# A change to a kernel

A Trainium2 kernel in raw Bass. Each change is traced through the code before it is run; then its result is given, and at the end why.

## The inputs

From the reference program:

~~~python
D_MODEL = 1024
BATCH = 1
SEQ = 512
DEPTH = 2
CHUNK = 64
N_META = 16
BLOCK_Q = 128
EPS = 1e-6
SB_HEADS = 8
SB_HEAD_DIM = D_MODEL // 16
SB_WIDTH = SB_HEADS * SB_HEAD_DIM
CONV_CH = D_MODEL // 2
CONV_K = 3
IN_COLS = 3 * SB_WIDTH + 3 * CONV_CH
POOL_WINDOWS = (2, 4, 8, 16)
POOL_CH = D_MODEL // len(POOL_WINDOWS)
PEER_HEADS = 8
PEER_NKEYS = 128
PEER_N = PEER_NKEYS * PEER_NKEYS
PEER_TOPK = 16
PEER_HALF = 128
PEER_TOKEN_BLOCK = 128
N_EVEN = (DEPTH + 1) // 2
N_ODD = DEPTH // 2
kernel_name = 'hybrid_stickbreak_conv_pool_peer_encoder'
_drawn_inputs = setup_inputs
def setup_inputs(seed: int = 0) -> dict:
    key = jax.random.key(seed)
    ks = jax.random.split(key, 16)
    f32 = jnp.float32
    nrm = lambda k, shape, scale: jax.random.normal(k, shape, f32) * scale
    gain = lambda k, shape: 1.0 + 0.02 * jax.random.normal(k, shape, f32)
    return {
        'x': nrm(ks[0], (BATCH, SEQ, D_MODEL), 1.0),
        'meta_tokens': nrm(ks[1], (N_META, D_MODEL), 1.0),
        'even_norm_g': gain(ks[2], (N_EVEN, D_MODEL)),
        'even_w_in': nrm(ks[3], (N_EVEN, D_MODEL, IN_COLS), D_MODEL ** -0.5),
        'even_q_norm_g': gain(ks[4], (N_EVEN, SB_HEAD_DIM)),
        'even_k_norm_g': gain(ks[5], (N_EVEN, SB_HEAD_DIM)),
        'even_conv_w': nrm(ks[6], (N_EVEN, CONV_K, CONV_CH), CONV_K ** -0.5),
        'even_w_out': nrm(ks[7], (N_EVEN, SB_WIDTH + CONV_CH, D_MODEL), (SB_WIDTH + CONV_CH) ** -0.5),
        'odd_norm_g': gain(ks[8], (N_ODD, D_MODEL)),
        'odd_pool_w': nrm(ks[9], (N_ODD, len(POOL_WINDOWS), POOL_CH, POOL_CH), POOL_CH ** -0.5),
        'odd_pool_scale': gain(ks[10], (N_ODD, D_MODEL)),
        'ffn_norm_g': gain(ks[11], (DEPTH, D_MODEL)),
        'peer_w_query': nrm(ks[12], (DEPTH, D_MODEL, PEER_HEADS * 2 * PEER_HALF), D_MODEL ** -0.5),
        'peer_sub_keys': nrm(ks[13], (DEPTH, 2, PEER_HEADS, PEER_NKEYS, PEER_HALF), PEER_HALF ** -0.5),
        'peer_u': nrm(ks[14], (DEPTH, PEER_N, D_MODEL), D_MODEL ** -0.5),
        'peer_v': nrm(ks[15], (DEPTH, PEER_N, D_MODEL), PEER_HEADS ** -0.5),
    }
def setup_inputs(seed=0):
    import zlib
    import numpy as np
    out = dict(_drawn_inputs(seed))
    spreads = {}
    factors = {'even_q_norm_g': 4.287,
     'even_k_norm_g': 3.897,
     'odd_norm_g': 10.816,
     'odd_pool_scale': 10.066,
     'ffn_norm_g': 2.998}
    for name, (base, spread) in spreads.items():
        noise = np.random.default_rng([zlib.crc32(name.encode()), seed]).standard_normal(out[name].shape)
        drawn = base * np.exp(spread * noise) if base else spread * noise
        out[name] = __import__('jax').numpy.asarray(drawn.astype(out[name].dtype))
    for name, factor in factors.items():
        out[name] = (out[name] * factor).astype(out[name].dtype)
    return out
~~~

## The kernel

This version passes the check below. Parts that the changes do not touch are left out, as marked.

~~~python
import itertools
import numpy as np
import concourse.bass as bass
from concourse import mybir
from contextlib import ExitStack
F32 = mybir.dt.float32
BF16 = mybir.dt.bfloat16
U32 = mybir.dt.uint32
ALU = mybir.AluOpType
ACT = mybir.ActivationFunctionType
AX = mybir.AxisListType
P = 128
# ... lines 13 to 18 left out
HEADS = 8
# ... lines 20 to 24 left out
TOPK = 16
EXPERTS = NKEYS * NKEYS
CHUNK = 16
# ... lines 28 to 67 left out
        before = [n for n in range(self.row) if ORDER[n] == self.group]
# ... lines 69 to 80 left out
def program(nc, x, x_T, x_cat, meta_tokens, mixer_small, even_w_in, even_w_out, odd_norm_g, odd_pool_w, odd_pool_scale, ffn_norm_g, peer_w_query,
# ... lines 82 to 84 left out
    with ctx:
# ... lines 86 to 96 left out
        psum = ctx.enter_context(nc.psum_tensor("psum", [P, 8, 512], F32))
# ... lines 98 to 153 left out
        sv = sb("sv", [P, LISTS, TOPK])
        si = sb("si", [P, LISTS, TOPK], U32)
        sif = sb("sif", [P, LISTS, TOPK])
        tv = sb("tv", [P, 2, TOPK])
        tpos = sb("tpos", [P, 2, TOPK], U32)
        ta = sb("ta", [P, 2, TOPK], U32)
        tb = sb("tb", [P, 2, TOPK], U32)
        ia = sb("ia", [P, 2, TOPK])
        ib = sb("ib", [P, 2, TOPK])
        iota16 = sb("iota16", [P, TOPK])
        top_s = sb("top_s", [P, P])
        top_i = sb("top_i", [P, P])
        soft = sb("soft", [P, P])
# ... lines 167 to 198 left out
        QUERY_BANK, LATE_BANK = psum[:, 4, :], psum[:, 5, :]
# ... lines 200 to 278 left out
        s_gate = sem("gates_ready")
        s_midx = sem("meta_indices_selected")
        s_gateT = sem("meta_gates_selected")
        s_mgate = sem("meta_gates_copied")
# ... lines 283 to 286 left out
        s_idx = sem("tile_routed")
# ... lines 288 to 298 left out
        s_meta_rows = sem("meta_rows_repeated")
# ... lines 300 to 323 left out
        def score_banks(pair, heads, bank, n):
            first = score_bank(pair, heads[0], bank)
            return psum[:, first:first + len(heads), 0:n]
# ... lines 327 to 459 left out
        def expert_constants(pool):
            nc.gpsimd.iota(iota16[:, :], pattern=[[1, TOPK]], base=0, channel_multiplier=0,
# ... lines 462 to 751 left out
        def late_bank(i):
            return psum[:, 3, :] if i in (4, 6) else LATE_BANK
        BANK_FREE = {4: 2, 5: 2, 6: 3, 7: 4, 8: 6, 9: 7}
        def project_tensor(pe, i):
            t, half = PROJECTED[i // 2], i % 2
            c = slice(512 * half, 512 * half + 512)
            dst = psum[0:rows_of(t), i, :] if i < 4 else late_bank(i)
            if i >= 4:
                pe.wait_ge(s_mix, BANK_FREE[i])
                pe.wait_ge(s_read, 1)
                wait(pe, s_q, 1 if i == 5 else 0)
                pe.wait_ge(s_x[t], 16)
                nc.tensor.matmul(dst, ident[:, :], hres[:, t, c], start=True, stop=False)
            for k in range(KD):
                last = nc.tensor.matmul(dst, catT[:, k, cols_of(t)], w_out_sb[:, k, c], start=(i < 4 and k == 0), stop=(k == KD - 1))
            last.then_inc(s_proj, 1)
# ... lines 768 to 785 left out
        def take_projected(act, i):
            act.wait_ge(s_proj, i - 1)
            t, half = PROJECTED[i // 2], i % 2
            nc.scalar.copy(hres[:, t, 512 * half:512 * half + 512], late_bank(i)).then_inc(s_mix, 1)
        def mixer_scalar(act):
# ... lines 791 to 864 left out
            def meta_residual():
# ... lines 866 to 869 left out
                norm_scalar(act, 0, META, META_ROWS)
# ... lines 871 to 903 left out
        def mixer_vector(dve):
# ... lines 905 to 980 left out
            def softplus(pair, heads, segment):
# ... lines 982 to 987 left out
                def keep_causal(v, first, rows=P):
                    n = v.shape[-1]
                    mask = causal[0:rows, first:first + n].unsqueeze(1).to_broadcast([rows, len(heads), n])
# ... lines 991 to 1053 left out
            for pair in range(1, HEAD_PAIRS):
# ... lines 1055 to 1059 left out
                if pair < HEAD_PAIRS - 1:
                    copy_qk_last(pair + 1)
                    if pair == 1:
                        norm_vector(dve, 0, META, META_ROWS, 0)
# ... lines 1064 to 1066 left out
        def norm_scalar(act, job, n, src):
            wait(act, s_hb, job)
            if not (isinstance(job, int) and job < 2):
                act.wait_ge(s_qT_ps, first_piece(job) - 1)
            apart(act)
            nc.scalar.activation(squares[0:n, :], src, ACT.Square, accum_out=ss[0:n, 0:1]).then_inc(s_hsq, 1)
            act.wait_ge(s_hsq, 2 * job + 1)
            nc.scalar.activation(rstd[0:n, 0:1], ss[0:n, 0:1], ACT.Ln, scale=1.0 / D, bias=eps_col[0:n, :]).then_inc(s_hsq, 1)
            act.wait_ge(s_hsq, 2 * job + 2)
            nc.scalar.activation(rstd[0:n, 0:1], rstd[0:n, 0:1], ACT.Exp, scale=-0.5).then_inc(s_hguess, 1)
# ... lines 1077 to 1085 left out
        def norm_vector(dve, job, n, src, layer):
            dve.wait_ge(s_hguess, job + 1)
            newton(dve, Steps(dve, s_hnewton, (NEWTON + 1) * job), rstd[0:n, 0:1], ss[0:n, 0:1], D, rstd[0:n, 0:1], s_hnewton)
            dve.wait_ge(s_hnewton, (NEWTON + 1) * (job + 1))
            dve.wait_ge(s_ffng, 16 * (layer + 1))
            hb_free(dve, job)
            nc.vector.scalar_tensor_tensor(out=hb_of(job)[0:n, :], in0=src, scalar=rstd[0:n, 0:1], in1=ffn_g[0:n, :],
                                           op0=ALU.mult, op1=ALU.mult).then_inc(s_hb, 1)
            dve.wait_ge(s_hb, job + 1)
# ... lines 1095 to 1122 left out
                                     ident[:, BLOCK * b:BLOCK * b + BLOCK], hb_of(job)[:, c],
                                     start=True, stop=True).then_inc(s_fill, 1)
        def start_tensor(pe, job, n, layer):
            pe.wait_ge(s_hb, job + 1)
            if isinstance(job, int) and job == 0:
                for k in range(KD):
                    last = nc.tensor.transpose(FB[:, n * k:n * k + n], hb_of(job)[0:n, P * k:P * k + P], ident[0:n, 0:n])
                last.then_inc(s_hbT_ps, 1)
                return
            pe.wait_ge(s_keys, 16 * (layer + 1))
            pe.wait_ge(s_wq, 16 * (KD - WQ_EARLY + KD * layer))
            if isinstance(job, int) and job == 2:
                pe.wait_ge(s_read, first_piece(2))
            elif not isinstance(job, int) or job > 2:
                pe.wait_ge(s_routed, first_piece(job) + 1)
            wait(pe, s_hbT, 2 * job)
            wait(pe, s_qT, first_piece(job))
            for k in range(KD):
                last = nc.tensor.transpose((FA, FB)[k // 4][:, n * (k % 4):n * (k % 4) + n], hb_of(job)[0:n, P * k:P * k + P],
                                           ident[0:n, 0:n])
            last.then_inc(s_hbT_ps, 1)
        def query_tensor(pe, piece, s, n, k0, k1, dst):
            for k in range(k0, k1):
                ins = nc.tensor.matmul(dst[0:n, :], hbT[:, k, 0:n], wq[:, k, bass.ts(s, 512)],
                                       start=(k == 0), stop=(k == KD - 1))
            if k1 == KD:
                ins.then_inc(s_q_ps, 1)
        def query_scalar(act, piece, n, src):
            act.wait_ge(s_q_ps, piece + 1)
            nc.scalar.copy(q_sb[0:n, :], src[0:n, :]).then_inc(s_q, 1)
        def queryT_tensor(pe, piece, n):
            pe.wait_ge(s_q, piece)
            apart(pe)
            for i in range(LISTS):
                last = nc.tensor.transpose(FB[:, n * i:n * i + n], q_sb[0:n, P * i:P * i + P], ident[0:n, 0:n])
            last.then_inc(s_qT_ps, 1)
        def queryT_scalar(act, piece, n):
            act.wait_ge(s_qT_ps, piece)
            nc.scalar.copy(q_T[:, :, 0:n], FB[:, 0:LISTS * n].rearrange("p (a n) -> p a n", a=LISTS)).then_inc(s_qT, 1)
        GROUPS = HEADS // 2
        def meta_queries_tensor(pe, k0, k1):
            pe.wait_ge(s_hbT, 2)
            if k0 == 0:
                pe.wait_ge(s_wq_first, 16 * WQ_EARLY)
            else:
                pe.wait_ge(s_wq, 16 * (KD - WQ_EARLY))
            for k in range(k0, k1):
                for g in range(GROUPS):
                    last = nc.tensor.matmul(FB[32 * g:32 * g + 32, :], hbT[:, k, 0:32], wq[:, k, 512 * g:512 * g + 512],
                                            start=(k == 0), stop=(k == KD - 1))
                    if k == KD - 1:
                        last.then_inc(s_meta_q_ps, 1)
        def meta_turned_tensor(pe):
            pe.wait_ge(s_meta_q, 1)
            for i in range(LISTS):
                last = nc.tensor.transpose(FB[:, P * i:P * i + P], q_sb[:, P * i:P * i + P], ident[:, :])
            last.then_inc(s_q_ps, 1)
        def meta_scores_tensor(pe):
            pe.wait_ge(s_qT, 1)
            pe.wait_ge(s_keys, 16)
            for i in range(LISTS):
                for g in range(GROUPS):
                    last = nc.tensor.matmul(FB[32 * g:32 * g + 32, P * i:P * i + P], q_T[:, i, 32 * g:32 * g + 32],
                                            keysT[:, LISTS * g + i, :], start=True, stop=True)
                    if i == LISTS - 1 and g < GROUPS - 1:
                        last.then_inc(s_spread, 1)
            last.then_inc(s_sc, 1)
        def meta_query_scalar(act):
            act.wait_ge(s_meta_q_ps, GROUPS)
            nc.scalar.copy(q_sb[:, :], FB).then_inc(s_meta_q, 1)
        def meta_turned_scalar(act):
            act.wait_ge(s_q_ps, 1)
            nc.scalar.copy(q_T[:, :, :], FB.rearrange("p (a n) -> p a n", a=LISTS)).then_inc(s_qT, 1)
        META_IDX, META_GATE = QUERY_BANK[:, 0:TOPK], QUERY_BANK[:, TOPK:2 * TOPK]
        def meta_select_tensor(pe, table, dst, done):
            for e in range(2):
                last = nc.tensor.matmul(dst, sel[:, e, :], table[:, TOPK * e:TOPK * e + TOPK], start=(e == 0), stop=(e == 1))
            last.then_inc(done, 1)
        def meta_indices_vector(dve):
            dve.wait_ge(s_midx, 1)
            nc.vector.tensor_scalar(idxT[:, cols(0)], META_IDX, 0.0, None, ALU.add).then_inc(s_idx, 1)
        def meta_gates_vector(dve):
            dve.wait_ge(s_gateT, 1)
            nc.vector.tensor_copy(gateT[:, cols(0)], META_GATE).then_inc(s_mgate, 1)
        def meta_rows_tensor(pe):
            pe.wait_ge(s_setup, SETUP_STEPS)
            pe.wait_ge(s_hd, 1)
            for half in range(2):
                last = nc.tensor.matmul(meta_rows[:, half, :], spread[:, :], meta_hf[:, 512 * half:512 * half + 512],
                                        start=True, stop=True)
            last.then_inc(s_meta_rows, 1)
        def scores_tensor(pe, piece, s, n):
            pe.wait_ge(s_qT, piece + 1)
            for i in range(LISTS):
                lists = keysT[:, bass.ds(LISTS * s + i, 1), :].rearrange("p a k -> p (a k)")
                last = nc.tensor.matmul(FA[0:n, P * i:P * i + P], q_T[:, i, 0:n], lists, start=True, stop=True)
            last.then_inc(s_sc, 1)
        s_read = sem("key_scores_read")
        s_meta_q_ps = sem("meta_queries_multiplied")
        s_meta_q = sem("meta_queries_copied")
        s_spread = sem("meta_scores_ready")
        s_routed_in = sem("key_numbers_as_floats")
        s_onehot = sem("onehot_step")
        def topk_stages(dve, piece, s, n, meta=False):
            c = Steps(dve, s_topk, TOPK_STEPS * piece)
            e = Steps(dve, s_onehot, 8 * piece)
            r = slice(0, n)
            lists = [(FB if meta else FA)[r, P * i:P * i + P] for i in range(LISTS)]
            works = [work[r, P * i:P * i + P] for i in range(LISTS)]
            cands = [cand[r, 256 * h:256 * h + 256] for h in range(2)]
            cworks = [work[r, 256 * h:256 * h + 256] for h in range(2)]
            cand4 = cand[r, :].rearrange("p (h a b) -> p h a b", h=2, a=TOPK)
            work4 = work[r, :].rearrange("p (h a b) -> p h a b", h=2, a=TOPK)
            def best8(vals, src):
                c.settle()
                apart(dve)
                for i in range(len(src)):
                    c.did(nc.vector.max(vals[r, i, 0:8], src[i]))
            def numbers8(vals, idx, src, dst, done=None):
                c.settle()
                apart(dve)
                for i in range(len(src)):
                    c.did(nc.vector.max_index(idx[r, i, 0:8], vals[r, i, 0:8], src[i]))
                for i in range(len(src)):
                    ins = nc.vector.match_replace(dst[i], vals[r, i, 0:8], src[i], -3e38)
                    if done is not None and i == len(src) - 1:
                        ins.then_inc(done, 1)
                    else:
                        c.did(ins)
            def next8(vals, dst):
                c.settle()
                apart(dve)
                for i in range(len(dst)):
                    c.did(nc.vector.max(vals[r, i, 8:16], dst[i]))
            def next_numbers8(vals, idx, dst):
                c.settle()
                apart(dve)
                for i in range(len(dst)):
                    c.did(nc.vector.max_index(idx[r, i, 8:16], vals[r, i, 8:16], dst[i]))
            def lists_best():
                if meta:
                    dve.wait_ge(s_spread, GROUPS - 1)
                dve.wait_ge(s_sc, piece + 1)
                apart(dve)
                for i in range(LISTS):
                    c.did(nc.vector.max(sv[r, i, 0:8], lists[i]))
            def lists_numbers():
                numbers8(sv, si, lists, works, s_read)
                dve.wait_ge(s_read, piece + 1)
            def sums():
                c.settle()
                v = sv[r, :, :].rearrange("p (h a) k -> p h a k", a=2)
                for h in range(2):
                    c.did(nc.vector.tensor_tensor(cand4[:, h], v[:, h, 0, :].unsqueeze(2).to_broadcast([n, TOPK, TOPK]),
                                                  v[:, h, 1, :].unsqueeze(1).to_broadcast([n, TOPK, TOPK]), ALU.add))
                nc.vector.tensor_copy(sif[r, :, :], si[r, :, :]).then_inc(s_routed_in, 1)
            def split_places():
                c.settle()
                nc.vector.tensor_copy(top_s[r, bass.ts(s, 2 * TOPK)], tv[r, :, :].rearrange("p a b -> p (a b)"))
                c.did(nc.vector.tensor_scalar(ta[r, :, :], tpos[r, :, :], 4, None, ALU.logical_shift_right))
                c.did(nc.vector.tensor_scalar(tb[r, :, :], tpos[r, :, :], TOPK - 1, None, ALU.bitwise_and))
                c.settle()
                for src, hot in ((ta, cand4), (tb, work4)):
                    for h in range(2):
                        e.did(nc.vector.tensor_tensor(hot[:, h], src[r, h, :].unsqueeze(2).to_broadcast([n, TOPK, TOPK]),
                                                      iota16[r, :].unsqueeze(1).to_broadcast([n, TOPK, TOPK]), ALU.is_equal))
            def look_up():
                e.settle()
                dve.wait_ge(s_routed_in, piece + 1)
                for a_, hot in ((0, cand4), (1, work4)):
                    for h in range(2):
                        e.did(nc.vector.tensor_tensor(hot[:, h], hot[:, h],
                                                      sif[r, 2 * h + a_, :].unsqueeze(1).to_broadcast([n, TOPK, TOPK]), ALU.mult))
# ... lines 1296 to 1299 left out
            def number():
                c.settle()
                nc.vector.scalar_tensor_tensor(out=top_i[r, bass.ts(s, 2 * TOPK)], in0=ia[r, :, :].rearrange("p a b -> p (a b)"),
# ... lines 1303 to 1309 left out
        TOPK_STAGES = 13
        def counted(job):
            return 1 if isinstance(job, int) and job == 0 else job
        def piece_indices(dve, s):
            c = slice(2 * TOPK * s, 2 * TOPK * s + 2 * TOPK)
            nc.vector.tensor_scalar(idxT[:, c], top_i[:, c], 0.0, None, ALU.add).then_inc(s_piece, 1)
            t3 = top_s[:, c].rearrange("p (h k) -> p h k", k=TOPK)
            s3 = soft[:, c].rearrange("p (h k) -> p h k", k=TOPK)
            if s == 0:
                dve.wait_ge(s_gateT, 1)
            nc.vector.tensor_tensor(s3, t3, t3[:, :, 0:1].to_broadcast([P, 2, TOPK]), ALU.subtract).then_inc(s_plog, 1)
        def piece_exponentials(act, s):
            act.wait_ge(s_plog, s + 1)
            c = slice(2 * TOPK * s, 2 * TOPK * s + 2 * TOPK)
            nc.scalar.activation(soft[:, c], soft[:, c], ACT.Exp).then_inc(s_pexp, 1)
        def piece_gates(dve, s):
            h = slice(2 * s, 2 * s + 2)
            c = slice(2 * TOPK * s, 2 * TOPK * s + 2 * TOPK)
            s3 = soft[:, c].rearrange("p (h k) -> p h k", k=TOPK)
            dve.wait_ge(s_pexp, s + 1)
            t = Steps(dve, s_pstep, 3 * s)
            t.did(nc.vector.tensor_reduce(soft_sum[:, h], s3, AX.X, ALU.add))
            t.settle()
            t.did(nc.vector.reciprocal(soft_r[:, h], soft_sum[:, h]))
            t.settle()
            t.did(nc.vector.tensor_tensor(gateT[:, c].rearrange("p (h k) -> p h k", k=TOPK), s3,
                                          soft_r[:, h].unsqueeze(2).to_broadcast([P, 2, TOPK]), ALU.mult))
            t.settle()
        def logits_vector(dve, job, n, heads=HEADS):
            r = slice(0, n)
            dve.wait_ge(s_routed, first_piece(job + 1) + 1)
            t3 = top_s[r, 0:TOPK * heads].rearrange("p (h k) -> p h k", k=TOPK)
            s3 = soft[r, 0:TOPK * heads].rearrange("p (h k) -> p h k", k=TOPK)
            nc.vector.tensor_tensor(s3, t3, t3[:, :, 0:1].to_broadcast([n, heads, TOPK]), ALU.subtract).then_inc(s_exp_in, 1)
        def gates_vector(dve, job, n, heads=HEADS):
            r = slice(0, n)
            s3 = soft[r, 0:TOPK * heads].rearrange("p (h k) -> p h k", k=TOPK)
            dve.wait_ge(s_exp, counted(job))
            c = Steps(dve, s_tail, GATE_STEPS * (counted(job) - 1))
            c.did(nc.vector.tensor_reduce(soft_sum[r, 0:heads], s3, AX.X, ALU.add))
            c.settle()
            c.did(nc.vector.reciprocal(soft_r[r, 0:heads], soft_sum[r, 0:heads]))
            c.settle()
            nc.vector.tensor_tensor(s3, s3, soft_r[r, 0:heads].unsqueeze(2).to_broadcast([n, heads, TOPK]), ALU.mult).then_inc(s_gate, 1)
        def cols(u):
            return slice(2 * P, 2 * P + META) if isinstance(u, int) and u == 0 else bass.ds(CHUNK * ((u + 15) % 16), CHUNK)
        def tables_vector(dve, job, n, layer):
            dve.wait_ge(s_gate, counted(job))
# ... lines 1358 to 1361 left out
            nc.vector.tensor_copy(gateT[:, bass.ds(col, n)], soft[:, 0:n]).then_inc(s_gtab, 1)
            nc.vector.tensor_scalar(idxT[:, bass.ds(col, n)], top_i[:, 0:n], float(EXPERTS * layer), None,
                                    ALU.add).then_inc(s_idx, 1)
        def tail_scalar(act, job, n, heads=HEADS):
            act.wait_ge(s_exp_in, counted(job))
            nc.scalar.activation(soft[0:n, 0:TOPK * heads], soft[0:n, 0:TOPK * heads], ACT.Exp).then_inc(s_exp, 1)
# ... lines 1368 to 1464 left out
        def batch_rows(m):
            j, c, rows = BATCHES[m]
            first = CHUNK * number(j, c)
            return first + rows[0], first + rows[-1] + 1
# ... lines 1469 to 1527 left out
        def open_block(pe, j, b):
# ... lines 1529 to 1532 left out
            for n in range(PARTS):
                nc.tensor.matmul(block_part(b, n), ident[:, block_rows(b)], tile_of(j % XT)[:, part_cols(n)],
# ... lines 1535 to 1554 left out
        def staged_cells(u, table, staging):
            c = (u - 1) % TILE_CHUNKS
            col = P * ((u - 1) // TILE_CHUNKS % 2) + 2 * TOPK * (c // 2)
# ... lines 1558 to 1570 left out
        def stage_gates(act, u, par):
            j, c = (u - 1) // TILE_CHUNKS, (u - 1) % TILE_CHUNKS
            if j == 0:
                act.wait_ge(s_pstep, 3 * (c // 2 + 1))
            else:
                act.wait_ge(s_gtab, j)
            if u > 2:
                act.wait_ge(s_gmul, QUADS * (u - 1))
            for cell, entry in staged_cells(u, gateT, gate_u[par]):
                nc.scalar.copy(cell, entry).then_inc(s_gate_u, 1)
        s_gmul = sem("gated_dots_ready")
        def columns_scalar(act, j, c, hooks=()):
            u = number(j, c)
            par = 0 if j is None else (1 + c) % 2
            for i in range(CHUNK):
                b, rows = batch(j, c, i)
                m, n = QUADS * u + b, len(rows)
                if i == rows[0]:
                    act.wait_ge(s_garg, m + 1)
                    wait(act, s_weight, m)
                    if m < EARLY_BATCHES:
                        nc.scalar.activation(ge[:, 0:n], ga[:, 0:n], ACT.Exp, scale=-GELU_B).then_inc(s_gexp, 1)
                    else:
                        nc.scalar.activation(ge[:, 0:n], ga[:, 0:n], ACT.Exp, scale=-GELU_B).then_inc(s_gact, 1)
                        act.wait_ge(s_gact, 2 * (m - EARLY_BATCHES) + 1)
                        nc.scalar.activation(ge[:, 0:n], ge[:, 0:n], ACT.Ln, bias=1.0).then_inc(s_gact, 1)
                        act.wait_ge(s_gact, 2 * (m - EARLY_BATCHES) + 2)
                        nc.scalar.activation(ge[:, 0:n], ge[:, 0:n], ACT.Exp, scale=-1.0).then_inc(s_gexp, 1)
                    act.wait_ge(s_weight, m + 1)
                wait(act, s_acc, PARTS * (CHUNK * u + i + 1 - W_SLOTS))
                base = fold if j is None else block_fold
                nc.scalar.activation(w_col[:, i % W_SLOTS, 0:base.shape[-1]], base[:, :], ACT.Copy,
                                     scale=weight[par][:, i:i + 1]).then_inc(s_wcol, 1)
                at_token(hooks, i)
# ... lines 1605 to 1650 left out
        def gelu_weights(pool, m):
# ... lines 1652 to 1657 left out
            else:
                pool.wait_ge(s_mgate, 1)
# ... lines 1660 to 1668 left out
        def dots_vector(dve, j, c, hooks=()):
            u = number(j, c)
            par = 0 if j is None else (1 + c) % 2
            for i in range(CHUNK):
                at = Place(j, i if j is None else CHUNK * c + i)
                b, rows_now = batch(j, c, i)
                m = QUADS * u + b
                if i == 0 and u > 1:
                    dve.wait_ge(s_gmul, QUADS * (u - 1))
                dve.wait_ge(s_ring[at.group], 16 * (at.uses + 1))
                if j is None:
                    rows = meta_rows.rearrange("p a b -> p (a b)")
                else:
                    f = (TILE_ROWS * j + CHUNK * c + i) // RUN
                    rows = rows_for((f + 1) % 2)
                    if i % RUN == 0:
                        dve.wait_ge(s_fill, FILL_STEPS * (f + 1))
                cell = u_cell(at)
                nc.vector.scalar_tensor_tensor(out=cell, in0=cell, scalar=1.0, in1=rows,
                                               op0=ALU.mult, op1=ALU.mult, accum_out=dot[par][:, i:i + 1]).then_inc(s_dot, 1)
                if i == rows_now[0] and 1 <= m <= EARLY_BATCHES:
                    if i > 0:
                        early_weights(dve, u, m - 1, par, batch(j, c, i - 1)[1])
                    else:
                        early_weights(dve, u - 1, m - 1, 1 - par, range(CHUNK - QUAD, CHUNK))
                if i == rows_now[-1] and m < EARLY_BATCHES:
                    dve.wait_ge(s_dot, CHUNK * u + i + 1)
                    early_argument(dve, m, par, rows_now)
                at_token(hooks, i)
        def tile_of(slot, n=P):
            return hres[0:n, bass.ds(slot, 1), :].rearrange("p a d -> p (a d)")
        LAST = 2 * XT - 1
        FILL_AHEAD = 12
        TAKE_AT = 4
        def rows_for(half):
            return hd[:, bass.ds(half, 1), :].rearrange("p a d -> p (a d)")
        def of_chunk(hooks, c):
            return [(at - CHUNK * c, f) for at, f in hooks if CHUNK * c <= at < CHUNK * c + CHUNK]
        TOOK, TURNED, TURN_TOOK, SCORE, SORT = 3, 4, 7, 8, 15
        QUERIED = (7, 27, 47, 67)
        def routing_tensor(pe, job, queried=QUERIED, first=0):
            def query(p, s, k):
                def step():
                    if k == 0:
                        pe.wait_ge(s_hbT, 2 * job + 2)
                        pe.wait_ge(s_qT, p)
                    query_tensor(pe, p, s, P, k, k + 1, FB)
                return step
            def score(p, s):
                pe.wait_ge(s_read, p)
                scores_tensor(pe, p, s, P)
            hooks = []
            for n, at in enumerate(queried):
                s = first + n
                p = first_piece(job) + s
                hooks += [(at + 1 - KD + k, query(p, s, k)) for k in range(KD)]
                hooks += [(at + TURNED, lambda p=p: queryT_tensor(pe, p, P)),
                          (at + SCORE, lambda p=p, s=s: score(p, s))]
            return hooks
        def routing_scalar(act, job, queried=QUERIED, first=0):
            hooks = []
            for n, at in enumerate(queried):
                p = first_piece(job) + first + n
                hooks += [(at + TOOK, lambda p=p: query_scalar(act, p, P, FB)),
                          (at + TURN_TOOK, lambda p=p: queryT_scalar(act, p, P))]
            return hooks
        def routing_vector(dve, job, queried=QUERIED, first=0, done=None):
            hooks = []
            for n, at in enumerate(queried):
                s = first + n
                stages = topk_stages(dve, first_piece(job) + s, s, P)
                hooks += [(at + SORT + i, stages[i]) for i in range(TOPK_STAGES)]
                if done is not None:
                    hooks += [(at + SORT + TOPK_STAGES, lambda s=s: done(dve, s))]
            return hooks
        def tables_hooks(dve, job, layer, at):
            return [(at, lambda: logits_vector(dve, job, P)), (at + 3, lambda: gates_vector(dve, job, P)),
                    (at + 4, lambda: tables_vector(dve, job, P, layer))]
        def start_stages_tensor(pe, job, k, at=88):
            if k is None:
                return [(at + 10, lambda: start_tensor(pe, job, P, 0))]
            return ([(at + 4 + g, lambda g=g: pool_diff_tensor(pe, k, job, g)) for g in range(4)] +
                    [(at + 12 + g, lambda g=g: pool_mix_tensor(pe, k, g)) for g in range(4)] +
                    [(at + 26, lambda: start_tensor(pe, job, P, 1))])
        def start_stages_scalar(act, job, k, src, at=88):
            def norm():
                if k is not None:
                    act.wait_ge(s_padd, k)
                norm_scalar(act, job, P, src)
            if k is None:
                return [(at, norm), (at + 14, lambda: transposed_scalar(act, job, P))]
            return [(at, lambda: pool_norm_scalar(act, k, job, P, src)), (at + 11, lambda: pool_scalar(act, k, job)),
                    (at + 22, norm), (at + 30, lambda: transposed_scalar(act, job, P))]
        def start_stages_vector(dve, job, k, src, at=88):
            if k is None:
                return [(at + 16, lambda: norm_vector(dve, job, P, src, 0))]
# ... lines 1765 to 1771 stand in the diff
        @block.sync
        def _(sp_):
            mixer_sync(sp_)
            gain_sync(sp_, 0)
            wq_sync(sp_, 0, 0, WQ_EARLY)
            wq_sync(sp_, 0, WQ_EARLY, KD)
            keys_sync(sp_, 0)
            odd_weights_sync(sp_)
            meta_prev_sync(sp_)
            wq_sync(sp_, 1, 0, KD)
            keys_sync(sp_, 1)
            gain_sync(sp_, 1)
            for t in range(XT - 1):
                sp_.wait_ge(s_yadd, TAKEN * (XT + t + 1))
                sp_.dma_start(out[0, P * t:P * t + P, :], hres[:, t, :]).then_inc(s_out, 16)
            for pair in range(2):
                n = P // 2
                sp_.wait_ge(s_yadd, TAKEN * LAST + TAKEN // 2 * (pair + 1))
                sp_.dma_start(out[0, P * (XT - 1) + n * pair:P * (XT - 1) + n * pair + n, :],
                              hres[n * pair:n * pair + n, XT - 1, :]).then_inc(s_out, 16)
            sp_.wait_ge(s_out, 16 * (XT + 1))
        @block.gpsimd
        def _(pool):
            n = mixer_constants(pool)
            assert n == MIXER_CONSTANTS
            mixer_values(pool)
            pool.wait_ge(s_meta_rows, 1)
            gather_pool(pool, None, 0)
            def tile(j):
                for c in range(TILE_CHUNKS):
                    if j == 0 and c == EARLY_TILE_ROWS // CHUNK:
                        rows = EARLY_TILE_ROWS % CHUNK
                        gather_pool(pool, j, c, range(rows))
                        late_constants(pool)
                        gather_pool(pool, j, c, range(rows, CHUNK))
                    else:
                        gather_pool(pool, j, c)
                    if j == 1 and c < len(WINDOWS):
                        band_of_window(pool, c)
            for j in range(LAST + 1):
                tile(j)
            gelu_rest(pool)
        @block.scalar
        def _(act):
            mixer_scalar(act)
            def first_query(s):
                query_scalar(act, first_piece(1) + s, P, (LATE_BANK, QUERY_BANK)[s])
                queryT_scalar(act, first_piece(1) + s, P)
            tail_scalar(act, 0, P, 2)
            act.wait_ge(s_idx, 1)
            stage_u(act, 0, 0)
            act.wait_ge(s_mix, 2)
# ... lines 1824 to 1831 stand in the diff
                stage_u(act, 1, 1)
            def tile(j, hooks, more=True):
                if j == 0:
                    take_meta_sum(act)
                else:
                    hooks = list(hooks) + [(TAKE_AT, lambda: take_blocks(act, nc.scalar.copy, j - 1, 1))]
                hooks = list(hooks) + [(TILE_ROWS - 2 * RUN + TAKE_AT, lambda: take_blocks(act, nc.scalar.copy, j, 0))]
                for c in range(TILE_CHUNKS):
                    stage = []
                    if more or c < TILE_CHUNKS - 1:
                        def next_indices(c=c):
                            if c == TILE_CHUNKS - 1:
                                act.wait_ge(s_idx, j + 2)
                            if isinstance(j, int) and j == 0 and c % 2 and c < TILE_CHUNKS - 1:
                                act.wait_ge(s_piece, (c + 1) // 2 + 1)
                            stage_u(act, number(j, c) + 1, c % 2)
                        stage = [(0, next_indices),
                                 (8, lambda c=c: stage_gates(act, number(j, c) + 1, c % 2))]
                    columns_scalar(act, j, c, stage + of_chunk(hooks, c))
            def iteration(j, start=()):
# ... lines 1852 to 1864 stand in the diff
                 routing_scalar(act, 2, FIRST_QUERIED) + [(104, lambda: tail_scalar(act, 2, P))] +
                 start_stages_scalar(act, 3, None, tile_of(2), FIRST_START))
            iteration(1, start_stages_scalar(act, 4, None, tile_of(3)))
            iteration(2, start_stages_scalar(act, 5, 1, tile_of(0)))
            for j in range(3, LAST - 1):
                iteration(j, start_stages_scalar(act, j + 3, j - 1, tile_of(j - 2)))
            iteration(LAST - 1)
            tile(LAST, (), more=False)
            take_blocks(act, nc.scalar.copy, LAST, 1, (0, 1))
        @block.vector
        def _(dve):
            mixer_vector(dve)
            dve.wait_ge(s_iota, 1)
            nc.vector.memset(tv[:, :, :], 0.0).then_inc(s_routed, 1)
# ... lines 1879 to 1889 stand in the diff
            def tile(j, hooks):
                for c in range(TILE_CHUNKS):
                    dots_vector(dve, j, c, of_chunk(hooks, c))
            def iteration(j, layer, start=()):
                tile(j, routing_vector(dve, j + 2) + tables_hooks(dve, j + 2, layer, 96) + list(start))
# ... lines 1895 to 1907 stand in the diff
                 start_stages_vector(dve, 3, None, tile_of(2), FIRST_START) + [(122, lambda: fold_gain_vector(dve))])
            iteration(1, 0, start_stages_vector(dve, 4, None, tile_of(3)))
            iteration(2, 0, start_stages_vector(dve, 5, 1, tile_of(0)))
            for j in range(3, LAST - 1):
                iteration(j, 1, start_stages_vector(dve, j + 3, j - 1, tile_of(j - 2)))
            iteration(LAST - 1, 1)
            tile(LAST, ())
            take_blocks(dve, nc.vector.tensor_copy, LAST, 1, (2, 3))
        @block.tensor
# ... lines 1917 to 1934 stand in the diff
            first_query(0)
# ... lines 1936 to 1941 stand in the diff
                                       for g in range(2, RUNS + 2 if j < LAST else RUNS)]
                for c in range(TILE_CHUNKS):
                    sums_tensor(pe, j, c, of_chunk(hooks, c))
            def iteration(j, start=()):
                tile(j, routing_tensor(pe, j + 2) + list(start))
            pe.wait_ge(s_setup, SETUP_STEPS)
            open_meta_sum(pe)
            early = routing_tensor(pe, 1, META_QUERIED, 2)
            rows = ([n // 2 for n in range(16)] + [8, 9] + [11, 12, 13, 14, 15] +
                    [CHUNK + n for n in range(4)] + [CHUNK + 5 + n for n in range(PRODUCT_STEPS)])
            assert len(rows) == 4 * PRODUCT_STEPS
            products = [(row, lambda n=n: project_step(pe, n)) for n, row in enumerate(rows)]
            meta_sums_tensor(pe, of_chunk(products, 0) + [(8, lambda: fill_tensor(pe, 0)),
                                             (CHUNK + RUN - FILL_AHEAD, lambda: fill_tensor(pe, 1))] + of_chunk(early, 0))
            tile(0, [(at - CHUNK, f) for at, f in early if at >= CHUNK] + [(at - CHUNK, f) for at, f in products if at >= CHUNK] +
                 [(15, lambda: pe.wait_ge(s_mix, 2 * XT)), (25, lambda: start_tensor(pe, 2, P, 0))] +
                 routing_tensor(pe, 2, FIRST_QUERIED) + start_stages_tensor(pe, 3, None, FIRST_START))
            iteration(1, start_stages_tensor(pe, 4, None))
            iteration(2, start_stages_tensor(pe, 5, 1))
            for j in range(3, LAST - 1):
                iteration(j, start_stages_tensor(pe, j + 3, j - 1))
            iteration(LAST - 1)
            tile(LAST, ())
_INS = ["x", "x_T", "x_cat", "meta_tokens", "mixer_small", "even_w_in", "even_w_out",
        "odd_norm_g", "odd_pool_w", "odd_pool_scale", "ffn_norm_g", "peer_w_query", "keys_T", "peer_uv", "peer_vu"]
def kernel(**inputs):
    import concourse.bacc as bacc
    from concourse.bass_utils import run_bass_kernel_spmd
    nc = bacc.Bacc("TRN2", target_bir_lowering=False, num_devices=1, dynamic_dma_scratch_size=4096)
    arrays, args = {}, []
    inputs = dict(inputs)
    keys = np.asarray(inputs["peer_sub_keys"])
    inputs["keys_T"] = keys.transpose(0, 4, 2, 1, 3).reshape(2, P, 2 * HEADS, NKEYS)
    inputs["x_cat"] = np.concatenate([inputs["meta_tokens"], inputs["x"][0]])
    inputs["x_T"] = inputs["x_cat"].T
    inputs["mixer_small"] = np.concatenate(
        [np.asarray(inputs["even_norm_g"][0]).reshape(KD, P).T] +
        [np.tile(np.asarray(inputs[name][0]), P // DH)[:, None] for name in ("even_q_norm_g", "even_k_norm_g")] +
        [np.asarray(inputs["even_conv_w"][0]).reshape(3, 4, P).transpose(2, 0, 1).reshape(P, 12)], axis=1)
    inputs["peer_uv"] = np.concatenate([inputs["peer_u"], inputs["peer_v"]], axis=2)
    inputs["peer_vu"] = np.concatenate([inputs["peer_v"], inputs["peer_u"]], axis=2)
    for name in _INS:
        a = np.ascontiguousarray(inputs[name])
        arrays[f"in_{name}"] = a
        args.append(nc.dram_tensor(f"in_{name}", a.shape, mybir.dt.from_np(a.dtype), kind="ExternalInput").ap())
    out = nc.dram_tensor("out", (1, SEQ, D), F32, kind="ExternalOutput").ap()
    program(nc, *args, out)
    r = run_bass_kernel_spmd(nc, [arrays], core_ids=[0])
    return r.results[0]["out"]
~~~

## The check

Each version is built for the chip and then run in the instruction-level simulator with its race detector on. The run must end, and the outputs must be finite and agree with the reference within bounds. A version can fail by a data race, a semaphore race, a deadlock, NaN or inf, wrong values, a read of memory that it has not written, or a refusal by the build. The simulator fills memory that was never written with NaN and refuses most reads of bytes that still belong to an earlier tile. The race detector takes semaphore waits and drains, with what follows from them, as order. Queue order serves between TensorE's matmuls and transposes, except in the row-tile case below; on another engine it does not order a compute instruction's write after an earlier compute instruction's read, whatever the distance. It also counts as data races, when nothing orders them, two engines on one PSUM bank and 32-partition quadrant, reads included; two matmuls from different row tiles of one tiling mode into one bank and quadrant; and two Pool instructions in which different Q7 cores both read or both write the same 16 partitions, the cores being counted from each operand's start partition. A wait on an engine's compute instruction covers its earlier compute instructions. Most reads of SBUF or PSUM bytes last written under another tensor's name are refused, padding included.

## Change 1, to the kernel above

~~~diff
--- before.py
+++ after.py
@@ -1765,7 +1765,8 @@
             return [(at + 8, lambda: pool_norm_vector(dve, k, P, src, job)), (at + 23, lambda: pool_vector(dve, k, src, job)),
                     (at + 30, lambda: norm_vector(dve, job, P, src, 1))]
         META_QUERIED = (13, 29)
-        SECOND_SORT = 8
+        FIRST_SORT = 4
+        SECOND_SORT = FIRST_SORT + 8
         FIRST_QUERIED = (36, 50, 64, 78)
         FIRST_START = 92
         block = ctx.enter_context(nc.Block())
@@ -1824,8 +1825,8 @@
             norm_scalar(act, 1, P, tile_of(0))
             transposed_scalar(act, 1, P)
             first_query(0)
+            first_query(1)
             take_projected(act, 4)
-            first_query(1)
             take_projected(act, 5)
             def first_indices():
                 act.wait_ge(s_piece, 1)
@@ -1852,13 +1853,13 @@
                 tile(j, routing_scalar(act, j + 2) + [(94, lambda: tail_scalar(act, j + 2, P))] + list(start))
             act.wait_ge(s_setup, SETUP_STEPS)
             early = routing_scalar(act, 1, META_QUERIED, 2)
-            columns_scalar(act, None, 0, [(4, first_indices), (5, lambda: piece_exponentials(act, 0)),
+            columns_scalar(act, None, 0, [(7, first_indices), (9, lambda: piece_exponentials(act, 0)),
                                           (5, lambda: take_projected(act, 6)), (10, lambda: take_projected(act, 7)),
-                                          (12, lambda: stage_gates(act, 1, 1))] +
+                                          (15, lambda: stage_gates(act, 1, 1))] +
                            of_chunk(early, 0))
             tile(0, [(at - CHUNK, f) for at, f in early if at >= CHUNK] +
                  [(4, lambda: take_projected(act, 8)), (14, lambda: take_projected(act, 9)),
-                  (4, lambda: piece_exponentials(act, 1)), (22, lambda: norm_scalar(act, 2, P, tile_of(1))),
+                  (8, lambda: piece_exponentials(act, 1)), (22, lambda: norm_scalar(act, 2, P, tile_of(1))),
                   (24, lambda: piece_exponentials(act, 2)), (28, lambda: transposed_scalar(act, 2, P)),
                   (30, lambda: pool_norm_scalar(act, 0, 3, META, META_ROWS)),
                   (40, lambda: piece_exponentials(act, 3))] +
@@ -1879,11 +1880,10 @@
             dve.wait_ge(s_routed, 1)
             for stage in topk_stages(dve, 0, 0, P, meta=True):
                 stage()
-            dve.wait_ge(s_meta_rows, 1)
             logits_vector(dve, 0, P, 2)
+            gates_vector(dve, 0, P, 2)
             dve.wait_ge(s_v_in, HEAD_PAIRS)
             meta_indices_vector(dve)
-            gates_vector(dve, 0, P, 2)
             add_projected(dve, 2)
             add_projected(dve, 3)
             norm_vector(dve, 1, P, tile_of(0), 0)
@@ -1895,13 +1895,13 @@
             dve.wait_ge(s_meta_rows, 1)
             first = topk_stages(dve, first_piece(1), 0, P)
             second = topk_stages(dve, first_piece(1) + 1, 1, P)
-            early = ([(i // 2, first[i]) for i in range(TOPK_STAGES)] + [(7, lambda: piece_indices(dve, 0))] +
+            early = ([(FIRST_SORT + i // 2, first[i]) for i in range(TOPK_STAGES)] + [(FIRST_SORT + 7, lambda: piece_indices(dve, 0))] +
                      [(SECOND_SORT + i, second[i]) for i in range(TOPK_STAGES)] +
                      [(SECOND_SORT + TOPK_STAGES, lambda: piece_indices(dve, 1))] +
                      routing_vector(dve, 1, META_QUERIED, 2, piece_indices))
-            dots_vector(dve, None, 0, [(0, lambda: meta_gates_vector(dve))] + of_chunk(early, 0) + [(11, lambda: piece_gates(dve, 0))])
+            dots_vector(dve, None, 0, [(0, lambda: meta_gates_vector(dve))] + of_chunk(early, 0) + [(15, lambda: piece_gates(dve, 0))])
             tile(0, [(at - CHUNK, f) for at, f in early if at >= CHUNK] +
-                 [(9, lambda: piece_gates(dve, 1)), (28, lambda: norm_vector(dve, 2, P, tile_of(1), 0)),
+                 [(13, lambda: piece_gates(dve, 1)), (28, lambda: norm_vector(dve, 2, P, tile_of(1), 0)),
                   (32, lambda: piece_gates(dve, 2)), (37, lambda: pool_norm_vector(dve, 0, META, META_ROWS)),
                   (47, lambda: piece_gates(dve, 3))] +
                  routing_vector(dve, 2, FIRST_QUERIED) + tables_hooks(dve, 2, 0, 107) +
@@ -1917,18 +1917,16 @@
         def _(pe):
             mixer_tensor(pe)
             project_tensor(pe, 2)
-            meta_rows_tensor(pe)
+            project_tensor(pe, 3)
             pe.wait_ge(s_routed, 2)
             meta_select_tensor(pe, top_i, META_IDX, s_midx)
-            project_tensor(pe, 3)
-            project_tensor(pe, 4)
+            pe.wait_ge(s_gate, 1)
+            meta_select_tensor(pe, soft, META_GATE, s_gateT)
+            meta_rows_tensor(pe)
             start_tensor(pe, 1, P, 0)
             pe.wait_ge(s_hbT, 4)
             def first_query(s):
                 query_tensor(pe, first_piece(1) + s, s, P, 0, KD, (LATE_BANK, QUERY_BANK)[s])
-                if s == 0:
-                    pe.wait_ge(s_gate, 1)
-                    meta_select_tensor(pe, soft, META_GATE, s_gateT)
                 queryT_tensor(pe, first_piece(1) + s, P)
                 pe.wait_ge(s_read, first_piece(1) + s)
                 scores_tensor(pe, first_piece(1) + s, s, P)
@@ -1936,6 +1934,7 @@
             pe.wait_ge(s_idx, 1)
             pe.wait_ge(s_mgate, 1)
             first_query(1)
+            project_tensor(pe, 4)
             project_tensor(pe, 5)
             def tile(j, hooks):
                 hooks = list(hooks) + [(RUN * g - FILL_AHEAD, lambda g=g: fill_tensor(pe, RUNS * j + g))
~~~

### Trace

1. The hunks in order.
   - Constants: `FIRST_SORT = 4` is new. `SECOND_SORT` goes from 8 to 12.
   - ACT prologue: `first_query(1)` now stands before `take_projected(act, 4)`. It touches s_q_ps, s_q, s_qT_ps, s_qT, s_proj, s_mix, banks 3, 4 and 5, and `FB`.
   - ACT hooks of the meta chunk: `first_indices` 4 to 7, `piece_exponentials(0)` 5 to 9, `stage_gates` 12 to 15. In tile 0, `piece_exponentials(1)` goes 4 to 8.
   - DVE prologue: the `s_meta_rows` wait before `logits_vector` is gone, and `gates_vector` stands before the `s_v_in` wait.
   - DVE hooks: the first sort moves from `i // 2` to `FIRST_SORT + i // 2`, `piece_indices(0)` 7 to 11, `piece_gates(0)` 11 to 15, `piece_gates(1)` 9 to 13.
   - PE prologue: project 3 moves ahead of the s_routed wait. Both meta selects come next, then `meta_rows_tensor`. The gate select leaves `first_query`.
   - PE: `project_tensor(pe, 4)` now follows `first_query(1)`.

2. PE prologue, early part. The order is project 2, project 3, s_routed >= 2, index select, s_gate >= 1, gate select, meta rows. Could s_gate hang? `gates_vector` waits `s_exp >= counted(0) = 1`. ACT's `tail_scalar(act, 0, P, 2)` waits s_exp_in >= 1 from `logits_vector`. Neither needs `meta_rows_tensor` now that DVE's early `s_meta_rows` wait is gone, so that chain ends. Pool waits `s_meta_rows` only after `mixer_values`, and DVE's `s_v_in` wait is on work with a `mixer_values` origin as far as the names go. No cycle appears there.

3. Both selects write QUERY_BANK, bank 4: columns 0:16 for indices, 16:32 for gates. Can the gate select meet DVE's read of META_IDX in the same bank? `meta_indices_vector` waits only `s_midx >= 1`, then reads bank 4. PE, after s_midx, waits `s_gate >= 1`, which `gates_vector` raises before DVE reaches `meta_indices_vector`. Nothing then orders the gate matmuls against DVE's read of bank 4. DVE does pass `s_v_in` first, but that wait is on something other than the gate select. The Trainium skill's PSUM page states that two engines in one bank and quadrant collide even at disjoint columns. In the old order PE had `s_gate` raised after `meta_indices_vector` on DVE, and so covered the read. This is an open pair: a possible bank race.

4. s_mix and s_proj for project 4 and 5. `BANK_FREE` gives s_mix >= 2 for both; project 5 also waits s_q >= 1. ACT `take_projected(4)` waits s_proj >= 3, and `take_projected(5)` waits s_proj >= 4. Project 5 writes LATE_BANK after query 0's copy (s_q >= 1). In PE order, projects 4 and 5 both follow all of `first_query(1)`.

5. What `first_query(1)` on PE needs, with `first_piece(1)` taken as 1 (the meta piece is 0, and the passing waits fit this). It waits s_mgate >= 1. It multiplies into QUERY_BANK and `queryT_tensor` waits s_q >= 2, served by ACT's moved `first_query(1)`. Then comes `pe.wait_ge(s_read, 2)`. s_read is raised by `numbers8(sv, si, lists, works, s_read)` in `lists_numbers`: the meta sort gives 1, and piece 1, the list `first`, gives 2.

6. When does DVE run that? `lists_best` and `lists_numbers` are the first two stages, `first[0]` and `first[1]`. Both get `FIRST_SORT + 0 = 4`. Before the change both stood at hook 0. They are hooks of `dots_vector(dve, None, 0, ...)`, run by `at_token(hooks, i)`, the last statement of trip i.

7. DVE trips by hand, u = 0, j None.
   - Trip 0: ring wait, dot, hook 0 `meta_gates_vector` waits s_gateT >= 1 (already issued by PE) and raises s_mgate. PE moves into `first_query(1)`.
   - Trips 1 and 2: dots.
   - Trip 3 ends batch 0 for a QUAD of 4 rows: s_dot >= 4, `early_argument`. The value of QUAD is among the left-out lines; its name, and `range(CHUNK - QUAD, CHUNK)` for the last batch, point to 4.
   - Trip 4: `i == rows_now[0]` and m = 1, so with `1 <= m <= EARLY_BATCHES`, `early_weights(dve, 0, 0, ...)` runs before `at_token(hooks, 4)`.

8. Does `early_weights` need ACT? Its body is left out. On the ACT side, for m < EARLY_BATCHES, the only step is `activation(ge..., ACT.Exp, scale=-GELU_B).then_inc(s_gexp, 1)`, after which ACT waits `s_weight >= m + 1`. The weight must be formed from `ge`, so DVE's early step has to follow that exponential of batch 0.

9. Where does ACT issue that exponential? In `columns_scalar(act, None, 0, ...)`, trip 0. That stands behind `take_projected(act, 4)` and `take_projected(act, 5)`, which wait s_proj >= 3 and >= 4. ACT is one in-order queue, so trip 0 cannot start before them.

10. The chain together: ACT is at s_proj >= 3, needing PE's project 4. PE is in `first_query(1)` at s_read >= 2, needing DVE's `first[1]` at hook 4. DVE is in trip 4 at `early_weights`, needing ACT's exponential of batch 0. ACT's exponential is behind s_proj >= 3. Is there another supplier? s_proj's counts up to 4 come only from `project_tensor`; counts 1 and 2 come from projects 2 and 3. s_read's second count comes only from piece 1. Nothing else breaks the ring.

11. Compare the old order as a test of this reading. There `first[0]` and `first[1]` ran in trip 0's hooks, before any `early_weights`, so s_read reached 2 without ACT entering `columns_scalar`. PE then finished query 1 and project 5, and ACT went on. The old version closes; the shift to row 4 is what joins the ring.

12. Remaining hooks. `first_indices` at ACT row 7 waits s_piece from DVE row 11, and DVE's next ACT-dependent step is row 12, so that pair would be sound. `stage_gates` at row 15 waits s_pstep >= 3 from DVE row 15, after weight batch 3 at row 12: sound. Second sort 12 to 24 plus indices 25 (tile row 9) and gates at tile row 13 keep order.

13. Weighing. The ring in step 10 holds on every schedule, given a batch of four rows and an early step that reads ACT's exponential. The bank 4 pair in step 3 precedes it in time, but depends on how late DVE's `s_v_in` wait is met and on whether left-out lines order it. The forecast is a hang, with the bank race as the second candidate.

Verdict before the run: it deadlocks (chance of passing: 6 in 100).

### Result

The version failed with a data race.

~~~text
PsumBankConflict: PSUM bank conflict (core 0): DVE READ(psum) and the earlier PE WRITE(psum) both use PSUM bank 4, partitions 0-31, and nothing orders them: the earlier instruction is PE instruction #771 and engine DVE is only synchronized with PE instructions through #769.
Prior Instruction I-23254 :  PE Matmult out=[dt.float32@psum_set+2064:[[4096, 128], [1, 16]]] in=[dt.float32@soft_set+16:[[128, 128], [1, 16]], dt.float32@sel_set+128:[[256, 128], [1, 128]]] start_tensor_calc=False stop_tensor_calc=True tile_size=(128, 128) tile_position=(0, 0)  update:S[meta_gates_selected]++1
Current Instruction I-17223 : DVE TensorScalarPtr wait:S[meta_indices_selected]>=1 out=[dt.uint32@idxT_set+256:[[272, 128], [1, 16]]] in=[dt.float32@psum_set+2048:[[4096, 128], [1, 16]], 0] op0=AluOpType.add reverse0=False op1=AluOpType.bypass reverse1=False apply_transpose=False is_tensor_scalar_addr=False is_scalar_tensor_tensor=False is_tensor_tensor_scan=False negate_second_output=False  update:S[tile_routed]++1
~~~

## Trying a fix

Step 3 already found this fault. `meta_indices_vector` waits `s_midx` only, so its read at 2048 is ordered through PE #769, while the gate select's #771 writes 2064 in bank 4. The DVE needs `s_gateT >= 1` there. Step 10's ring, likely hidden behind it, is cured by a first sort at row 3.

~~~diff
--- before.py
+++ after.py
@@ -1201,4 +1201,5 @@
         def meta_indices_vector(dve):
             dve.wait_ge(s_midx, 1)
+            dve.wait_ge(s_gateT, 1)
             nc.vector.tensor_scalar(idxT[:, cols(0)], META_IDX, 0.0, None, ALU.add).then_inc(s_idx, 1)
         def meta_gates_vector(dve):
@@ -1766,5 +1767,5 @@
                     (at + 30, lambda: norm_vector(dve, job, P, src, 1))]
         META_QUERIED = (13, 29)
-        FIRST_SORT = 4
+        FIRST_SORT = 3
         SECOND_SORT = FIRST_SORT + 8
         FIRST_QUERIED = (36, 50, 64, 78)
~~~

Both selects end before the DVE reads bank 4, and `gates_vector` already stands earlier, so the added wait cannot close a cycle. At row 3 `s_read` reaches 2 before `early_weights` of trip 4, so PE can leave `first_query(1)` and reach projects 4 and 5. The second part rests on a batch of four rows, which is likely. A lost order from the moved `meta_rows_tensor` remains the main risk. Chance of passing: 77 in 100.

The patched version passed the check.

The run confirms that `s_gateT >= 1` cures the bank 4 race. The patched version was not run on a chip. The index copy now always follows the gate select; the overlap that this removes was the race itself. `s_midx` becomes a redundant wait there. Both sorts start one row earlier than the change set them. `FIRST_SORT = 3` was not tested alone: it rests on a guess at QUAD and `early_weights`, so neither the ring nor its cure is proven.

## Why change 1 failed

The rule that decides the case is in the check and on the PSUM page of the Trainium skill: two engines may not be in one bank and quadrant together, disjoint columns or not.

In the passing kernel `gates_vector` stood after `meta_indices_vector`, so `s_gate` covered the read. The `s_hb` wait in `start_tensor(pe, 1, P, 0)` covered it too.

On a chip an overlap would raise `PSUM_COLLISION` and could return wrong indices, by the same page; whether the two accesses would overlap there was not run.

The trace in hindsight. Step 3 found the exact pair and the old protection. Step 13 went wrong by ranking it second: the bank pair "depends on how late DVE's `s_v_in` wait is met". That assumed that lateness matters. The race detector takes waits and drains, with what follows from them, as order, so `dve.wait_ge(s_v_in, HEAD_PAIRS)` could help only if its producers came after the gate matmuls. PE's order puts the gate select before the `s_read` and `s_proj` steps on which the ring depends, and DVE's read of the indices stands before its trip 4, so this fault is met before the ring could close.

Step 13 said that the ring holds on every schedule, given a batch of four rows and an early step that reads ACT's exponential, yet it ranked that conditional ring first. The race ended the failing run before the ring could show, and the patched version moved the first sort as well, so its pass does not tell whether the ring was there. It stays likely at most.

Step 2's view that the meta chain ends agrees with the run reaching the gate matmul. Step 12 has a slip: at row 12 the call is `early_weights(dve, u, m - 1, ...)` with m = 3, so under the same QUAD of 4 it forms the weights of batch 2, not batch 3.

To carry over. When a signal is moved ahead of an engine's access to a PSUM bank and quadrant, check whether that signal was what kept another engine's access to the same bank and quadrant away, a read or a write, at the same columns or at others. Rank such an unordered pair by its place in the program, ahead of a later suspected deadlock.
